# A change to a kernel

A Trainium2 kernel in raw Bass. Each change is traced through the code before it is run; then its result is given, and at the end why.

## The inputs

From the reference program:

~~~python
D_MODEL = 1024
BATCH = 1
SEQ = 256
DEPTH = 2
CONV_CH = D_MODEL // 4
CONV_WIDTH = 31
MOBA_HEADS = 4
MOBA_HEAD_DIM = D_MODEL // 16
MOBA_WIDTH = MOBA_HEADS * MOBA_HEAD_DIM
MOBA_BLOCK = 256
MOBA_TOPK = 3
MOBA_Q_CHUNK = 64
GLA_HEADS = 4
GLA_WIDTH = D_MODEL // 2
GLA_DV = GLA_WIDTH // GLA_HEADS
GLA_DK = GLA_DV // 2
GLA_GATE_RANK = 16
GLA_TAU = 16.0
GLA_CHUNK = 32
MIX_WIDTH = CONV_CH + MOBA_WIDTH + GLA_WIDTH
D_FF = 2816
FFN_CONV_WIDTH = 3
NORM_EPS = 1e-6
NEG_INF = -1e30
COL_A = 2 * CONV_CH
COL_B = 3 * MOBA_WIDTH
COL_C_Q = GLA_HEADS * GLA_DK
COL_C_K = GLA_HEADS * GLA_DK
COL_C_V = GLA_WIDTH
COL_C_G = GLA_GATE_RANK
COL_C_R = GLA_WIDTH
COL_C = COL_C_Q + COL_C_K + COL_C_V + COL_C_G + COL_C_R
IN_COLS = COL_A + COL_B + COL_C
CTX_LEN = 256
GRID_W = 64
HEAD_DIM = 64
N_HEADS = D_MODEL // HEAD_DIM
NA_HEADS = N_HEADS // 2
WA_HEADS = N_HEADS - NA_HEADS
WA_KV_HEADS = max(1, WA_HEADS // 4)
NA_KH = 8
NA_KW = 16
WA_WINDOW = 128
WA_BLOCK = 128
N_MOD = 9
def setup_inputs(seed=0):
    out = dict(first_inputs(seed))
    for name, value in second_inputs(seed + 1).items():
        if name != "x":
            out[name + "_2"] = value
    return out
def setup_inputs(seed=0):
    import zlib
    import numpy as np
    out = dict(_drawn_inputs(seed))
    spreads = {}
    factors = {'conv_b': 2.856,
     'conv_ln_b': 5.712,
     'ffn_conv_b': 2.914,
     'b_ada_2': 2.778,
     'norm_g_2': 8.0,
     'qk_norm_g_2': 8.0,
     'na_rpb_2': 8.0,
     'wa_sink_2': 8.0}
    for name, (base, spread) in spreads.items():
        noise = np.random.default_rng([zlib.crc32(name.encode()), seed]).standard_normal(out[name].shape)
        drawn = base * np.exp(spread * noise) if base else spread * noise
        out[name] = __import__('jax').numpy.asarray(drawn.astype(out[name].dtype))
    for name, factor in factors.items():
        out[name] = (out[name] * factor).astype(out[name].dtype)
    return out
~~~

## The kernel

This version passes the check below. Parts that the changes do not touch are left out, as marked.

~~~python
from contextlib import ExitStack
import numpy as np
import concourse.bass as bass
from concourse import mybir
F32 = mybir.dt.float32
F32R = mybir.dt.float32r
I32 = mybir.dt.int32
ALU = mybir.AluOpType
ACT = mybir.ActivationFunctionType
AX = mybir.AxisListType
P = 128
D = 1024
KT = D // P
SEQ = 256
CTX = 256
DEPTH = 2
# ... lines 17 to 21 left out
CHUNK = 32
NCH = SEQ // CHUNK
RING = 4
AHEAD = 3
UNIT = 1024
ADA_RING = 2
N_MOD = 9
MODS = N_MOD * KT
ADA_UNITS = DEPTH * MODS
EPS = 1e-6
LN_EPS = 1e-5
BIG = -1e30
MIX_COLS = 2832
G_COL = 2304
_par = {}
_n = 0
def _col(name, n):
    global _n
    _par[name] = _n
    _n += n
for _l in range(DEPTH):
    _col(f"mix_g{_l}", 8)
    _col(f"ffn_g{_l}", 8)
    _col(f"conv_w{_l}", 2 * TAPS)
    _col(f"conv_b{_l}", 2)
    _col(f"ln_g{_l}", 2)
    _col(f"ln_b{_l}", 2)
    _col(f"moba_g{_l}", 2)
    _col(f"gate_b{_l}", 2)
    _col(f"gla_g{_l}", 4)
    _col(f"ffn_conv{_l}", 16 * PAIRS)
    _col(f"norm_g{_l}", 24)
    _col(f"b_ada{_l}", MODS)
    _col(f"qk_g{_l}", 4)
    _col(f"sink{_l}", 8)
# ... lines 57 to 66 stand in the diff
class Stage:
    def __init__(self, kind, n_units, at, l=0, N=SEQ, blk=0, which=0, m0=0, pairs=0, ffn=0, gate=None, n=0,
                 last=False):
        self.kind, self.n_units = kind, n_units
        self.l, self.N, self.blk, self.which = l, N, blk, which
# ... lines 72 to 74 left out
        self.tok = at["tok"]
        self.h = at["h"]
        self.rs = at["rs"]
        self.sq = at["sq"]
        self.nm = at["nm"]
        self.ia = at["ia"]
# ... lines 81 to 87 stand in the diff
        self.i, self.tok, self.nk, self.scale = i, tok, nk, scale
        self.q, self.k, self.v, self.mask = q, k, v, mask
        self.sink, self.sinks, self.si = sink, sinks, si
        self.out, self.yi, self.dst = out, yi, dst
class Counter:
    def __init__(self):
# ... lines 94 to 112 stand in the diff
        for g in groups:
            add("up", units=4 * g, more=dict(tok=g, hid=g), l=l, N=N, blk=blk, m0=m0, pairs=g, ffn=which)
            add("down", units=2 * g, more=dict(tok=2), l=l, N=N, blk=blk, m0=m0, pairs=g, gate=gate, ffn=which)
            m0 += g
    def norm(l, N, blk, which):
        add("norm", more=dict(tok=1, h=8, rs=1, sq=1, nm=1), l=l, N=N, blk=blk, which=which)
    for l in range(DEPTH):
        norm(l, SEQ, 1, 0)
        add("in1", units=23, more=dict(tok=6, ia=1), l=l)
        add("att1", more=dict(tok=11, h=8, rs=3, sq=3, grp=4), l=l)
# ... lines 123 to 129 stand in the diff
        n2 = SEQ if last else SEQ + CTX
        add("mods", l=l)
        norm(l, SEQ + CTX, 2, 0)
        ffn(l, SEQ + CTX, 2, 0, 0)
        norm(l, SEQ + CTX, 2, 1)
        add("in2", units=18, more=dict(tok=5, ia=4), l=l, last=last)
        n = 4 * 2 * 2 * (n2 // SEQ)
        add("att2", more=dict(tok=1 + 4 + 8 + n, rs=1, grp=n, sunk=n // 2), l=l, last=last)
        add("out", units=8, more=dict(tok=2), l=l, N=n2, blk=2, gate=1)
        norm(l, n2, 2, 2)
# ... lines 140 to 142 left out
QB_ORDER = np.concatenate([np.arange(64) + 64 * h for t in range(4) for h in (t, t + 4)])
def bcast_last(ap, n):
    return ap.unsqueeze(2).to_broadcast([ap.shape[0], ap.shape[1], n])
def bcast_mid(ap, n):
    return ap.unsqueeze(1).to_broadcast([ap.shape[0], n, ap.shape[1]])
# ... lines 148 to 152 left out
def up_loop(eng, st, split, post):
    for j in range(4):
        split(st.u + j)
    def macro(k, more):
        for j in range(4):
            split(st.u + 4 * (1 + k) + j, more)
            post(j, st.tok + k, k + more)
    turns = (st.pairs - 1) // 2
    if turns > 1:
        with eng.Fori(0, turns) as i:
            for k in range(2):
                macro(k, 2 * i)
    else:
        for k in range(2 * turns):
            macro(k, 0)
    for k in range(2 * turns, st.pairs - 1):
# ... lines 169 to 171 left out
class Semaphores:
    def __init__(self, new):
        self.loaded = new("loaded")
        self.at_zero = new("at_zero")
        self.cond_ready = new("cond_ready")
        self.stored = new("stored")
# ... lines 178 to 184 stand in the diff
        self.stats = new("stats")
        self.var = new("var")
        self.log_var = new("log_var")
        self.rstd0 = new("rstd0")
        self.rstd = new("rstd")
# ... lines 190 to 230 left out
        self.mix_y = new("mix_y")
        self.mix_hi = new("mix_hi")
        self.dve_step = new("dve_step")
        self.qk_rb = new("qk_rb")
        self.roped = new("roped")
# ... lines 236 to 242 stand in the diff
        X = sb("X", [P, KT, 512])
        H_hi = sb("H_hi", [P, KT, 512], F32R)
        H_lo = sb("H_lo", [P, KT, 512], F32R)
        W_raw = sb("W_raw", [P, RING, UNIT])
# ... lines 247 to 259 stand in the diff
        R0 = sb("R0", [P, 112])
        T_ = sb("T_", [P, 112])
        RS = sb("RS", [P, 112])
        NM = sb("NM", [P, 2, 2])
# ... lines 264 to 270 stand in the diff
            size = 4 * int(np.prod(shape[1:]))
            assert off + size <= ARENA, (name, off, size)
            return nc.alloc_sbuf_tensor_at(name, shape, dt, offset=base + off)
        K = 1024
        HID_hi = at("HID_hi", 0, [P, 12 * 512], F32R)
        HID_lo = at("HID_lo", 24 * K, [P, 12 * 512], F32R)
        U = at("U", 48 * K, [P, 4, SEQ])
        SG = at("SG", 52 * K, [P, 2 * 512])
        HF = at("HF", 56 * K, [P, 2 * 512])
        SQ = at("SQ", 0, [P, KT, 512])
        TMP = at("TMP", 16 * K, [P, KT, 512])
        Q = at("Q", 0, [P, 8, 512])
        KM = at("KM", 16 * K, [P, 5, 512])
        V = at("V", 26 * K, [P, 4, 640])
        PR = at("PR", 36 * K, [P, 2, 2, 512])
        PTS = at("PTS", 44 * K, [P, 2, 2, 512])
        SQ2 = at("SQ2", 36 * K, [P, 13, 512])
        BT = at("BT", 52 * K, [P, 48, 64])
        ROT = at("ROT", 36 * K, [P, 5, SEQ])
        QG = at("QG", 4 * K, [P, 2, SEQ])
        KG = at("KG", 6 * K, [P, 2, SEQ])
        KD = at("KD", 8 * K, [P, 2, SEQ])
        OM = at("OM", 10 * K, [P, 2, SEQ])
        AC = at("AC", 12 * K, [P, 2, SEQ])
        SGM = at("SGM", 14 * K, [P, 2, SEQ])
        HC = at("HC", 52 * K, [P, 2, HALO + SEQ])
        GG = at("GG", 55 * K, [P, SEQ])
        VG = at("VG", 56 * K, [P, 2, 512])
        SR = at("SR", 60 * K, [P, 4, SEQ])
        ST = at("ST", 36 * K, [P, NCH, 2, P])
        EG = at("EG", 30 * K, [P, 2, SEQ])
        EN = at("EN", 32 * K, [P, 2, SEQ])
        ED = at("ED", 34 * K, [P, 2, SEQ])
        Z = at("Z", 20 * K, [P, 2, SEQ])
        LA = at("LA", 14 * K, [P, 2, SEQ])
# ... lines 306 to 312 stand in the diff
        def ps(tok):
            return psum[tok % 2]
        S = Semaphores(lambda name: ctx.enter_context(nc.semaphore(name)))
        raw_in, ada_in = S.raw_in, S.ada_in
        def con(name, n):
            o = _par["c_" + name]
            return CON[:, o:o + n]
        def par1(name, i=0, rows=slice(0, P)):
# ... lines 321 to 327 stand in the diff
            return GAIN[:, st.which, kt, half:half + 1]
        def shift_of(st, kt, half):
            return MOD[:, st.l, 3 * st.which * KT + kt, half:half + 1]
        def wait(eng, sem, value):
            if isinstance(value, int) and value <= 0:
                return
            eng.wait_ge(sem, value)
        def groups1(st):
            out = []
            causal = con("causal", 512)
            for t in range(2):
                for qt in range(2):
                    out.append(Group(
                        i=st.grp + len(out), tok=st.tok + 1 + len(out), nk=SEQ, scale=0.125,
                        q=Q[:, t, P * qt:P * qt + P], k=KM[:, t, 0:SEQ],
                        v=lambda h, kb, t=t: V[:, kb, 64 * (2 * t + h):64 * (2 * t + h) + 64],
                        mask=bcast_mid(causal[:, SEQ * qt:SEQ * qt + SEQ], 2), dst=OM[:, t, P * qt:P * qt + P]))
# ... lines 345 to 351 stand in the diff
                    for t in range(4):
                        n = len(out)
                        kt = 4 if wa else t
                        nk, k0 = (SEQ + CTX, 0) if qt < 2 else (CTX, SEQ)
                        g = Group(i=st.grp + n, tok=st.tok + 13 + n, yi=st.grp + n - 4 * DEPTH, nk=nk,
                                  q=Q[:, 4 * wa + t, P * qt:P * qt + P], k=KM[:, kt, k0:k0 + nk],
                                  v=lambda h, kb, k0=k0, v0=512 if wa else P * t:
                                  V[:, k0 // P + kb, v0 + 64 * h:v0 + 64 * h + 64],
                                  out=(slice(0, P), 4 * wa + t, slice(P * qt, P * qt + P)))
                        if wa:
                            o = _par[f"sink{st.l}"] + 2 * t
                            g.sinks = PAR[:, o:o + 2]
# ... lines 364 to 370 stand in the diff
                        out.append(g)
            return out
        def halves(N):
            return range(N // SEQ)
        block = ctx.enter_context(nc.Block())
        @block.sync
        def _(sp):
            sp.dma_start(X[:, :, 0:SEQ], xT).then_inc(S.loaded, 16)
            sp.dma_start(CON[:, :], const).then_inc(S.loaded, 16)
# ... lines 380 to 385 stand in the diff
            for u in range(RING):
                load(u, u, 0)
            full = TOTAL["u"] // RING
            with sp.Fori(1, full) as i:
                for j in range(RING):
                    load(j, i * RING + j, i * RING + j - RING + 1)
            for u in range(full * RING, TOTAL["u"]):
                load(u % RING, u, u - RING + 1)
            sp.wait_ge(S.evac, TOTAL["tok"])
            sp.dma_start(outT, X[:, :, 0:SEQ]).then_inc(S.stored, 16)
            sp.wait_ge(S.stored, 16)
        @block.gpsimd
        def _(pool):
# ... lines 399 to 408 stand in the diff
                pe.matmul(out, wl, xh, start=start, stop=False, skip_group_check=True)
                pe.matmul(out, wh, xl, start=False, stop=False, skip_group_check=True)
                return pe.matmul(out, wh, xh, start=False, stop=stop, skip_group_check=True)
            def open_token(tok):
                wait(pe, S.evac, tok - 1)
            def feat_unit(ub, m, tok, q, N, h_wait):
                slot = (ub) % RING
                pe.wait_ge(S.w_lo, ub + 1 + 4 * m)
                for t in range(2):
                    for k in range(4):
                        kt = 4 * (q % 2) + k
                        if h_wait is not None:
                            wait(pe, S.h_ready, h_wait(kt))
                        c = slice(256 * k + 128 * t, 256 * k + 128 * t + 128)
                        mm = three(ps(tok)[:, 2 * (q // 2) + t, 0:N], W_lo[:, slot, c], W_hi[:, slot, c],
                                   H_lo[:, kt, 0:N], H_hi[:, kt, 0:N], kt == 0, kt == KT - 1)
                mm.then_inc(S.units_done, 1)
            def feat_macro(ub, m, tok, N, h_wait=None):
                open_token(tok)
                for q in range(4):
                    feat_unit(ub + q, m, tok, q, N, h_wait if q < 2 else None)
            def token_macro(ub, tok, N, width):
                for q in range(2 * width):
                    slot = (ub + q) % RING
                    pe.wait_ge(S.w_lo, ub + q + 1)
                    for tt in range(N // P):
                        for k in range(4):
                            kt = 4 * (q % 2) + k
                            o = (q // 2) * 256
                            three_t(ps(tok)[:, tt, o:o + 256], kt, slice(P * tt, P * tt + P), slot,
# ... lines 439 to 441 left out
            def three_t(out, kt, tk, slot, w, start=None, stop=None):
                start = (kt == 0) if start is None else start
                stop = (kt == KT - 1) if stop is None else stop
                pe.matmul(out, H_lo[:, kt, tk], W_hi[:, slot, w], start=start, stop=False, skip_group_check=True)
                pe.matmul(out, H_hi[:, kt, tk], W_lo[:, slot, w], start=False, stop=False, skip_group_check=True)
                product.last = pe.matmul(out, H_hi[:, kt, tk], W_hi[:, slot, w], start=False, stop=stop,
                                         skip_group_check=True)
# ... lines 449 to 465 left out
            def norm(st):
# ... lines 467 to 469 left out
                pe.wait_ge(S.squared, st.sq + 1)
# ... lines 471 to 493 left out
            def scores(g):
                open_token(g.tok)
                for h in range(2):
                    b = slice(64 * h, 64 * h + 64)
                    mm = pe.matmul(ps(g.tok)[:, h, 0:g.nk], g.q[b], g.k[b], start=True, stop=True,
                                   skip_group_check=True)
# ... lines 500 to 507 left out
            def weighted(g):
                pe.wait_ge(S.probsT_sb, g.i + 1)
                for h in range(2):
                    n = g.nk // P
                    for kb in range(n):
                        mm = pe.matmul(ps(g.tok)[64 * h:64 * h + 64, 0, 0:P], g.v(h, kb),
                                       PTS[:, g.i % 2, h, P * kb:P * kb + P], start=(kb == 0), stop=(kb == n - 1),
                                       skip_group_check=True)
# ... lines 516 to 523 left out
            def att1(st):
# ... lines 525 to 565 left out
                for h in range(4):
                    b = slice(64 * (h % 2), 64 * (h % 2) + 64)
                    for tt in range(2):
                        o = (h // 2) * SEQ + tt * P
                        pe.matmul(ps(tok)[:, h % 2, o:o + P], VG[:, tt, P * h:P * h + P],
                                  AT[:, 4 * (h % 2) + 2 * tt + h // 2, :], start=True, stop=False,
                                  skip_group_check=True)
# ... lines 573 to 584 left out
                    mm = pe.matmul(ps(tok)[:, 2, 0:SEQ], con("mean256", 128), AC[:, t, :], start=(t == 0),
                                   stop=(t == 1), skip_group_check=True)
                mm.then_inc(S.mu, 1)
                pe.wait_ge(S.squared, st.sq + 1)
# ... lines 589 to 595 left out
                pe.wait_ge(S.squared, st.sq + 2)
# ... lines 597 to 604 left out
                pe.wait_ge(S.squared, st.sq + 3)
                stats(tok, [[SQA[:, 4 + t, P * tt:P * tt + P]] for t in range(4) for tt in range(2)],
                      con("ones", 1), 1)
                mm = spread(tok, st.rs + 2, [(ps(tok)[:, 1 + t // 2, SEQ * (t % 2) + P * tt:SEQ * (t % 2) + P * tt + P],
# ... lines 609 to 611 left out
            def out_proj(st):
# ... lines 613 to 616 left out
            def up(st):
# ... lines 618 to 622 left out
                open_token(st.tok)
# ... lines 624 to 626 left out
                if rest // 2 > 1:
                    with pe.Fori(0, rest // 2) as i:
# ... lines 629 to 636 left out
            def down(st):
                for hf in range(2):
                    tok = st.tok + hf
                    open_token(tok)
                    for j in range(st.pairs):
                        u = st.u + hf * st.pairs + j
                        pe.wait_ge(S.w_lo, u + 1)
                        pe.wait_ge(S.hid_ready, st.hid - st.pairs + j + 1)
                        for k in range(2):
                            for t in range(4):
                                c = slice(512 * k + P * t, 512 * k + P * t + P)
                                x = slice((2 * j + k) * st.N, (2 * j + k + 1) * st.N)
# ... lines 649 to 665 stand in the diff
                feat_macro(st.u, 0, st.tok, nq, hw)
                feat_macro(st.u + 4, 0, st.tok + 1, nq)
                feat_macro(st.u + 8, 0, st.tok + 2, 512)
                open_token(st.tok + 3)
                token_macro(st.u + 12, st.tok + 3, 512, 2)
                tok = st.tok + 4
                open_token(tok)
                for q in range(2):
                    u = st.u + 16 + q
                    pe.wait_ge(S.w_lo, u + 1)
                    for k in range(4):
                        kt = 4 * q + k
                        c = slice(256 * k, 256 * k + P)
                        three(ps(tok)[:, 0, :], W_lo[:, u % RING, c], W_hi[:, u % RING, c],
                              H_lo[:, kt, :], H_hi[:, kt, :], kt == 0, kt == KT - 1)
# ... lines 681 to 686 left out
            def att2(st):
                l, tok = st.l, st.tok
                nq = SEQ if st.last else 512
                open_token(tok)
                pe.wait_ge(S.in_act, st.ia)
                cols = qk_cols(st)
                stats(tok, [[SQ2[:, t, P * tt:P * tt + P]] for t, tt in cols], con("two", 2), 2)
                pe.wait_ge(S.rstd, st.rs + 1)
                for b, tiles in enumerate(((0, 4), (4, 8), (8, 12), (12, 13))):
                    tk = tok + 1 + b
                    open_token(tk)
                    for t in range(*tiles):
                        for tt in range((nq if t < 8 else 512) // P):
                            c = 2 * cols.index((t, tt))
                            for h in range(2):
                                mm = pe.matmul(ps(tk)[64 * h:64 * h + 64, t - tiles[0], P * tt:P * tt + P],
                                               RS[:, c + h:c + h + 1].to_broadcast([P, 64]), ident,
                                               start=True, stop=True, skip_group_check=True)
                    mm.then_inc(S.qk_rb, 1)
                tok += 5
                rp = _par[f"rpb{l}"]
                hot = _par["c_hot"]
                for b in range(8):
                    open_token(tok + b)
                    for j in range(8):
                        c2 = 8 * b + j
                        w = CON[0:64, hot + 63 - c2:hot + 191 - c2]
                        mm = pe.matmul(ps(tok + b)[:, 0, 48 * j:48 * j + 48], w, PAR[0:64, rp:rp + 48],
                                       start=True, stop=True, skip_group_check=True)
# ... lines 716 to 723 stand in the diff
                if st.kind in table:
                    table[st.kind](st)
        @block.scalar
        def _(act):
            def split(ub, m=0):
# ... lines 729 to 736 left out
            def rstd0(rs, n):
                act.wait_ge(S.var, rs + 1)
                act.activation(L_[:, 0:n], V_[:, 0:n], ACT.Ln).then_inc(S.log_var, 1)
                act.wait_ge(S.log_var, rs + 1)
                act.activation(R0[:, 0:n], L_[:, 0:n], ACT.Exp, scale=-0.5).then_inc(S.rstd0, 1)
            def norm(st):
                N = st.N
                wait(act, S.evac, st.tok)
                act.activation(SQ[:, :, 0:N], X[:, :, 0:N], ACT.Square).then_inc(S.squared, 1)
                rstd0(st.rs, N // P)
                if st.kind == "final":
# ... lines 748 to 750 left out
                for kt in range(KT):
                    act.wait_ge(S.scaled, 8 * st.nm + kt + 1)
# ... lines 753 to 760 left out
            def exps(g):
                act.wait_ge(S.negmax, g.i + 1)
                b = g.i % 2
                for h in range(2):
                    a = act.activation(PR[:, b, h, 0:g.nk], ps(g.tok)[:, h, 0:g.nk], ACT.Exp,
                                       bias=NM[:, b, h:h + 1], scale=g.scale, accum_out=SM[:, b, h:h + 1])
# ... lines 767 to 792 left out
            def in1(st):
# ... lines 794 to 800 left out
                act.activation(SR[:, :, :], ps(tok + 5)[:, :, 0:SEQ], ACT.Silu).then_inc(S.in_act, 1)
            def att1(st):
# ... lines 803 to 811 left out
                def decay():
                    act.wait_ge(S.gate_d, l + 1)
                    act.activation(EG[:, :, :], GS[:, :, :], ACT.Exp, scale=1.0 / 16).then_inc(S.gate_exps, 1)
                    act.activation(EN[:, :, :], GS[:, :, :], ACT.Exp, scale=-1.0 / 16).then_inc(S.gate_exps, 1)
# ... lines 816 to 831 left out
                act.activation(H_hi[:, 0:2, 0:SEQ], Y[:, 0:2, :], ACT.Copy).then_inc(S.mix_hi, 1)
                act.wait_ge(S.mix_y, 2 * l + 1)
                act.activation(H_hi[:, 2:4, 0:SEQ], Y[:, 2:4, :], ACT.Copy).then_inc(S.mix_hi, 1)
                act.wait_ge(S.mix_y, 2 * l + 2)
                act.activation(H_hi[:, 4:8, 0:SEQ], Y[:, 4:8, :], ACT.Copy).then_inc(S.mix_hi, 1)
# ... lines 837 to 839 left out
            def up(st):
                N = st.N
                if st.blk == 1:
                    def post(j, t, m):
                        if j == 0:
                            act.wait_ge(S.units_done, st.u + 4 + 4 * m)
                            o = _par[f"ffn_conv{st.l}"]
                            for b in range(4):
                                c = o + 4 * b + 16 * m
                                act.activation(U[:, b, :], ps(t)[:, b, 0:SEQ], ACT.Identity,
                                               scale=PAR[:, bass.ds(c + 2, 1)], bias=PAR[:, bass.ds(c + 3, 1)])\
                                   .then_inc(S.biased, 1)
                        if j == 1:
                            act.wait_ge(S.evac, st.tok + 1 + m)
                            act.activation(SG[:, 0:2 * SEQ], U[:, 0:2, :].rearrange("p a b -> p (a b)"), ACT.Silu)\
                               .then_inc(S.silued, 1)
                        if j == 2:
                            act.wait_ge(S.hid_f32, st.hid + m + 1)
                            act.activation(HID_hi[:, bass.ds(512 * m, 512)], HF[:, 0:512], ACT.Copy)\
                               .then_inc(S.hid_hi, 1)
                else:
                    def post(j, t, m):
                        if j == 0:
                            act.wait_ge(S.units_done, st.u + 4 + 4 * m)
                            act.activation(SG[:, 0:2 * N].rearrange("p (a b) -> p a b", a=2), ps(t)[:, 0:2, 0:N],
                                           ACT.Silu).then_inc(S.silued, 1)
                        if j == 2:
                            act.wait_ge(S.evac, st.tok + 1 + m)
                            act.activation(HID_hi[:, bass.ds(2 * N * m, 2 * N)], HF[:, 0:2 * N], ACT.Copy)\
# ... lines 869 to 883 left out
                done(u + 18)
                act.activation(SQ2[:, 12, :], ps(tok + 4)[:, 0, :], ACT.Square).then_inc(S.in_act, 1)
            def att2(st):
                rstd0(st.rs, 2 * len(qk_cols(st)))
# ... lines 888 to 895 stand in the diff
            for st in PLAN:
                if st.kind in table:
                    table[st.kind](st)
        @block.vector
        def _(dve):
# ... lines 901 to 908 left out
            def step(ins):
                count.steps += 1
                ins.then_inc(S.dve_step, 1)
                dve.wait_ge(S.dve_step, count.steps)
            def rstd(rs, src, n, size, eps):
                dve.wait_ge(S.stats, rs + 1)
                dve.tensor_scalar(V_[:, 0:n], src, 1.0 / size, eps, ALU.mult, ALU.add).then_inc(S.var, 1)
                dve.wait_ge(S.rstd0, rs + 1)
                step(dve.scalar_tensor_tensor(T_[:, 0:n], R0[:, 0:n], -0.5, R0[:, 0:n], ALU.mult, ALU.mult))
                step(dve.tensor_tensor(T_[:, 0:n], T_[:, 0:n], V_[:, 0:n], ALU.mult))
                dve.scalar_tensor_tensor(RS[:, 0:n], T_[:, 0:n], 1.5, R0[:, 0:n], ALU.add, ALU.mult)\
# ... lines 920 to 923 left out
            def norm(st):
# ... lines 925 to 927 left out
                rstd(st.rs, ps(tok)[:, 0, 0:N // P], N // P, D, EPS)
                dve.wait_ge(S.rstd_b, st.sq + 1)
                wait(dve, S.evac, st.tok)
                if st.kind == "final":
                    for kt in range(KT):
                        a = dve.scalar_tensor_tensor(X[:, kt, 0:N], X[:, kt, 0:N], par1("final_g", kt),
                                                     ps(tok)[:, 1, 0:N], ALU.mult, ALU.mult)
                    a.then_inc(S.evac, 1)
                    return
                for kt in range(KT):
# ... lines 938 to 943 left out
                for kt in range(KT):
                    dve.wait_ge(S.h_hi, 8 * st.nm + kt + 1)
# ... lines 946 to 956 left out
            def maxima(g):
# ... lines 958 to 965 left out
                else:
                    step(dve.tensor_reduce(NM[:, b, :], sc, AX.X, ALU.max, negate=True))
                    if g.sink is None:
                        dve.tensor_scalar(NM[:, b, :], NM[:, b, :], g.scale, None, ALU.mult).then_inc(S.negmax, 1)
# ... lines 970 to 1053 left out
            def att1(st):
# ... lines 1055 to 1058 left out
                for t in range(2):
                    b = par1(f"gate_b{l}", t)
                    dve.tensor_scalar(LA[:, t, :], lg[:, t, :], b, 0.0, ALU.add, ALU.min).then_inc(S.gate_min, 1)
# ... lines 1062 to 1072 left out
                def decay():
# ... lines 1074 to 1077 left out
                    dve.tensor_tensor(KG[:, :, :], KG[:, :, :], EN[:, :, :], ALU.mult).then_inc(S.gla_in, 1)
# ... lines 1079 to 1094 left out
                for c in range(NCH - 1):
                    for pair in range(2):
                        ds = ps(tok)[:, c % 4, (c // 4) * 256 + pair * 128:(c // 4) * 256 + pair * 128 + P]
                        dve.wait_ge(S.state, 16 * l + 2 * c + pair + 1)
                        e = CHUNK * c + CHUNK - 1
                        dve.scalar_tensor_tensor(ST[:, c + 1, pair, :], ST[:, c, pair, :], EG[:, pair, e:e + 1], ds,
                                                 ALU.mult, ALU.add).then_inc(S.state, 1)
# ... lines 1102 to 1112 left out
                dve.wait_ge(S.rstd_b, st.sq + 1)
# ... lines 1114 to 1120 left out
                dve.wait_ge(S.rstd_b, st.sq + 2)
# ... lines 1122 to 1128 left out
                dve.wait_ge(S.rstd_b, st.sq + 3)
# ... lines 1130 to 1143 left out
            def update(st, tok, m, end):
                done(end)
                dve.wait_ge(S.evac, tok)
                if st.blk == 1:
                    dve.tensor_tensor(X[:, 4 * m:4 * m + 4, 0:SEQ], ps(tok)[:, :, 0:SEQ],
                                      X[:, 4 * m:4 * m + 4, 0:SEQ], ALU.add).then_inc(S.evac, 1)
# ... lines 1150 to 1157 left out
            def out_proj(st):
# ... lines 1159 to 1163 left out
            def down(st):
# ... lines 1165 to 1170 left out
            def up(st):
                N = st.N
                if st.blk == 1:
                    def post(j, t, m):
                        if j == 0:
                            o = _par[f"ffn_conv{st.l}"]
                            for k in (1, 2):
                                for b in range(4):
                                    if k == 1:
                                        dve.wait_ge(S.biased, 4 * (st.hid) + 4 * m + b + 1)
                                    else:
                                        dve.wait_ge(S.conv1, 4 * (st.hid) + 4 * m + b + 1)
                                    c = o + 4 * b + 16 * m + 2 - k
                                    a = dve.scalar_tensor_tensor(U[:, b, k:SEQ], ps(t)[:, b, 0:SEQ - k],
                                                                 PAR[:, bass.ds(c, 1)], U[:, b, k:SEQ], ALU.mult, ALU.add)
# ... lines 1186 to 1188 left out
                        if j == 2:
                            dve.wait_ge(S.silued, st.hid + m + 1)
                            dve.tensor_tensor(HF[:, 0:512], SG[:, 0:512], U[:, 2:4, :].rearrange("p a b -> p (a b)"),
                                              ALU.mult).then_inc(S.hid_f32, 1)
                        if j == 3:
                            dve.wait_ge(S.hid_hi, st.hid + m + 1)
                            c = bass.ds(512 * m, 512)
                            dve.tensor_tensor(HID_lo[:, c], HF[:, 0:512], HID_hi.bitcast(F32)[:, c], ALU.subtract)\
                               .then_inc(S.hid_ready, 1)
                else:
                    def post(j, t, m):
                        if j == 1:
                            dve.wait_ge(S.silued, st.hid + m + 1)
                            wait(dve, S.hid_ready, st.hid + m)
                            dve.tensor_tensor(HF[:, 0:2 * N].rearrange("p (a b) -> p a b", a=2),
                                              SG[:, 0:2 * N].rearrange("p (a b) -> p a b", a=2),
                                              ps(t)[:, 2:4, 0:N], ALU.mult).then_inc(S.evac, 1)
                        if j == 3:
                            dve.wait_ge(S.hid_hi, st.hid + m + 1)
                            c = bass.ds(2 * N * m, 2 * N)
# ... lines 1209 to 1223 stand in the diff
                    g = bcast_last(PAR[:, o:o + 8], 2)
                    step(dve.tensor_scalar(GAIN[:, w, :, :], m9[:, 3 * w + 1, :, :], 1.0, None, ALU.add))
                    dve.tensor_tensor(GAIN[:, w, :, :], GAIN[:, w, :, :], g, ALU.mult)
                    a = dve.tensor_scalar(GATE[:, w, :, :], m9[:, 3 * w + 2, :, :], 1.0 if w == 1 else 0.5, None,
                                          ALU.mult)
                a.then_inc(S.gain_ready, 1)
            def in2(st):
                u, tok = st.u, st.tok
                nq = SEQ if st.last else 512
                for j in range(st.n_units + 1):
                    if j < st.n_units:
                        split(u + j)
                    if j in (4, 8, 12):
                        dve.wait_ge(S.in_act, st.ia + j // 4)
# ... lines 1238 to 1243 left out
                    if j == 18:
                        dve.wait_ge(S.in_act, st.ia + 4)
# ... lines 1246 to 1248 left out
            def att2(st):
# ... lines 1250 to 1253 left out
                rstd(st.rs, ps(tok)[:, 0, 0:n], n, 64, EPS)
                release(S.rstd, st.rs + 1)
                for b, (dst, gi, scale, w) in enumerate(((Q[:, 0:4, 0:nq], 0, 0.125, nq), (Q[:, 4:8, 0:nq], 2, 0.125, nq),
# ... lines 1257 to 1259 left out
                    if scale != 1.0:
                        step(dve.tensor_scalar(T_[:, 1:2], par1(f"qk_g{l}", gi), scale, None, ALU.mult))
# ... lines 1262 to 1264 left out
                    dve.scalar_tensor_tensor(dst, dst, gcol, ps(tok + 1 + b)[:, 0:k, 0:w], ALU.mult, ALU.mult)\
# ... lines 1266 to 1269 left out
                step(dve.stream_shuffle(ROT[:, 4, :], KM[:, 4, 0:SEQ], swap))
                cos, sin = con("cos", 256), con("sin", 256)
                dve.tensor_tensor(Q[:, 4:8, 0:SEQ], Q[:, 4:8, 0:SEQ], bcast_mid(cos, 4), ALU.mult)
                dve.tensor_tensor(KM[:, 4, 0:SEQ], KM[:, 4, 0:SEQ], cos, ALU.mult)
                step(dve.tensor_tensor(ROT[:, :, :], ROT[:, :, :], bcast_mid(sin, 5), ALU.mult))
                dve.tensor_tensor(Q[:, 4:8, 0:SEQ], Q[:, 4:8, 0:SEQ], ROT[:, 0:4, :], ALU.add)
                dve.tensor_tensor(KM[:, 4, 0:SEQ], KM[:, 4, 0:SEQ], ROT[:, 4, :], ALU.add).then_inc(S.roped, 1)
                tok += 5
                o = _par["c_colmask"]
                for b in range(8):
                    dve.wait_ge(S.bias_ps, 8 * l + b + 1)
                    src = ps(tok + b)[:, 0, 0:384].rearrange("p (c n) -> p n c", n=48)
                    dve.tensor_tensor(BT[:, :, 8 * b:8 * b + 8], src, bcast_mid(CON[:, o + 8 * b:o + 8 * b + 8], 48),
# ... lines 1283 to 1289 stand in the diff
                split(v - AHEAD)
            for st in PLAN:
                if st.kind in table:
                    table[st.kind](st)
def _constants():
    C_ = np.zeros((P, N_CONST), np.float32)
    def put(name, a):
        o = _par["c_" + name]
        a = a.reshape(a.shape[0], -1)
        C_[:a.shape[0], o:o + a.shape[1]] = a
    p = np.arange(P)
    put("ident", np.eye(P))
    put("ones", np.ones((P, 2)))
    put("mean256", np.full((P, P), 1.0 / 256))
    put("two", np.stack([p < 64, p >= 64], 1))
# ... lines 1305 to 1311 stand in the diff
    put("colmask", np.where((c2 >= c0) & (c2 < c0 + 16), 0.0, BIG))
    put("reset", np.tile(k[None] % CHUNK != 0, (P, 1)))
    inv = (np.float32(10000.0) ** (-np.arange(0, 32, 2, dtype=np.float32) / np.float32(32))).astype(np.float32)
    pos = np.stack([k // 64, k % 64]).astype(np.float32)
    ang = pos[(p % 64) // 32] * inv[p % 16][:, None]
    put("cos", np.cos(ang, dtype=np.float32))
    put("sin", np.where(p[:, None] % 32 < 16, -1, 1) * np.sin(ang, dtype=np.float32))
    hot = np.zeros((64, 191))
# ... lines 1320 to 1322 left out
    put("hot", hot)
    i, j = np.arange(P)[None], np.arange(P)[:, None]
    return C_, ((i // CHUNK == j // CHUNK) & (j <= i)).astype(np.int32)
def _columns(v):
    return v.reshape(-1, P).T
def _parameters(a):
    out = np.zeros((P, N_PAR), np.float32)
    def put(name, v):
        o = _par[name]
        out[:v.shape[0], o:o + v.shape[1]] = v
    for l in range(DEPTH):
        put(f"mix_g{l}", _columns(a["norm_mix_g"][l]))
        put(f"ffn_g{l}", _columns(a["norm_ffn_g"][l]))
        put(f"conv_w{l}", a["conv_w"][l].reshape(TAPS, 2, P).transpose(2, 0, 1).reshape(P, -1))
        for n, src in (("conv_b", "conv_b"), ("ln_g", "conv_ln_g"), ("ln_b", "conv_ln_b"), ("moba_g", "moba_out_g"),
                       ("gate_b", "gla_gate_b"), ("gla_g", "gla_out_g")):
            put(f"{n}{l}", _columns(a[src][l]))
        w = np.concatenate([a["ffn_conv_w"][l], a["ffn_conv_b"][l][None]])
        w = w.reshape(4, 2, PAIRS, 2, P).transpose(4, 2, 1, 3, 0)
        put(f"ffn_conv{l}", w.reshape(P, -1))
        put(f"norm_g{l}", _columns(a["norm_g_2"][l].reshape(-1)))
        put(f"b_ada{l}", _columns(a["b_ada_2"][l]))
        put(f"qk_g{l}", np.concatenate([a["qk_norm_g_2"][l].T] * 2))
        put(f"sink{l}", np.broadcast_to(a["wa_sink_2"][l][[0, 4, 1, 5, 2, 6, 3, 7]], (P, 8)))
        put(f"gate_w{l}", a["gla_gate_w"][l])
        r = a["na_rpb_2"][l].transpose(2, 0, 1)
        o = _par[f"rpb{l}"]
# ... lines 1350 to 1357 stand in the diff
    at = [0]
    def unit(block):
        n = block.shape[0] // P
        out[at[0]].reshape(P, n, UNIT // n)[:] = block.reshape(n, P, UNIT // n).transpose(1, 0, 2)
# ... lines 1362 to 1366 left out
    for st in PLAN:
# ... lines 1368 to 1379 left out
        if st.kind == "out":
            w = a["w_out" if st.blk == 1 else "w_out_2"][st.l]
            if st.blk == 2:
                w = np.concatenate([w[0:512], w[512:1024][QB_ORDER]])
            columns(w)
        if st.kind == "up":
# ... lines 1386 to 1389 left out
        if st.kind == "down":
# ... lines 1391 to 1394 left out
    return out.reshape(-1, UNIT)
def kernel(**inputs):
    import concourse.bacc as _bacc
    from concourse import mybir as _mybir
# ... lines 1399 to 1405 stand in the diff
        "wstream": _stream(a),
        "adastream": w_ada.reshape(-1, UNIT),
# ... lines 1408 to 1413 stand in the diff
    args = [nc.dram_tensor(n, v.shape, _mybir.dt.from_np(v.dtype), kind="ExternalInput").ap()
            for n, v in arrays.items()]
    args.append(nc.dram_tensor("outT", (P, KT, SEQ), F32, kind="ExternalOutput").ap())
    build_kernel(nc, *args)
    r = _run(nc, [arrays], core_ids=[0])
    got = r.results[0]["outT"]
    return np.ascontiguousarray(got.transpose(2, 1, 0).reshape(1, SEQ, D))
~~~

## The check

Each version is built for the chip and then run in the instruction-level simulator with its race detector on. The run must end, and the outputs must be finite and agree with the reference within bounds. A version can fail by a data race, a semaphore race, a deadlock, NaN or inf, wrong values, a read of memory that it has not written, or a refusal by the build. The simulator fills memory that was never written with NaN and refuses most reads of bytes that still belong to an earlier tile.

## Change 1, to the kernel above

~~~diff
--- before.py
+++ after.py
@@ -57,10 +57,9 @@
     _col(f"gate_w{_l}", 256)
     _col(f"rpb{_l}", 48)
 _col("final_g", 8)
-_col("cond", 16)
 N_PAR = _n
 _n = 0
-for _name, _k in (("ident", 128), ("ones", 2), ("mean256", 128), ("two", 2), ("causal", 512), ("band", 512),
+for _name, _k in (("ident", 128), ("ones", 2), ("mean256", 128), ("two", 2), ("causal", 512), ("band", 256),
                   ("colmask", 64), ("reset", 256), ("cos", 256), ("sin", 256), ("hot", 191)):
     _col("c_" + _name, _k)
 N_CONST = _n
@@ -81,7 +80,6 @@
         self.hid = at["hid"]
         self.grp = at["grp"]
         self.sunk = at["sunk"]
-        self.ada = at["ada"]
 class Group:
     def __init__(self, i, tok, nk, q, k, v, scale=1.0, mask=None, sink=None, sinks=None, si=0, out=None, yi=0,
                  dst=None):
@@ -94,19 +92,13 @@
         self.steps = 0
         self.last = None
 def make_plan():
-    c = dict(u=0, tok=0, h=0, rs=0, sq=0, nm=0, ia=0, hid=0, grp=0, sunk=0, ada=0)
+    c = dict(u=0, tok=0, h=0, rs=0, sq=0, nm=0, ia=0, hid=0, grp=0, sunk=0)
     stages = []
     def add(kind, units=0, more=(), **kw):
         stages.append(Stage(kind, units, c, **kw))
         c["u"] += units
         for name, n in dict(more).items():
             c[name] += n
-    def ada(n):
-        n = min(n, ADA_UNITS - c["ada"])
-        while n > 0:
-            k = min(n, 8, MODS - c["ada"] % MODS)
-            add("ada", more=dict(tok=1, ada=k), n=k)
-            n -= k
     def ffn(l, N, blk, which=0, gate=None):
         groups = [PAIRS] if N == SEQ else [6, 5]
         m0 = 0
@@ -123,7 +115,6 @@
         add("out", units=8, more=dict(tok=2), l=l, N=SEQ, blk=1)
         norm(l, SEQ, 1, 1)
         ffn(l, SEQ, 1)
-        ada(MODS)
     add("final", more=dict(tok=1, rs=1, sq=1), l=0, N=SEQ, blk=1)
     for l in range(DEPTH):
         last = l == DEPTH - 1
@@ -178,7 +169,7 @@
         self.w_hi = new("w_hi")
         self.w_lo = new("w_lo")
         self.units_done = new("units_done")
-        self.ada_used = new("ada_used")
+        self.mod_sums = new("mod_sums")
         self.evac = new("evac")
         self.gain_ready = new("gain_ready")
         self.squared = new("squared")
@@ -236,7 +227,7 @@
         self.bias_ps = new("bias_ps")
         self.raw_in = [new(f"raw_in{i}") for i in range(RING)]
         self.ada_in = [new(f"ada_in{i}") for i in range(ADA_RING)]
-def build_kernel(nc, xT, ctxT, wstream, adastream, par, const, imask, outT):
+def build_kernel(nc, xT, ctxT, wstream, adastream, par, const, imask, cond, outT):
     with ExitStack() as ctx:
         def sb(name, shape, dt=F32):
             return ctx.enter_context(nc.sbuf_tensor(name, shape, dt))
@@ -247,13 +238,14 @@
         W_hi = sb("W_hi", [P, RING, UNIT], F32R)
         W_lo = sb("W_lo", [P, RING, UNIT], F32R)
         A_raw = sb("A_raw", [P, ADA_RING, UNIT])
+        PROD = sb("PROD", [P, 1, UNIT])
         PAR = sb("PAR", [P, N_PAR])
         CON = sb("CON", [P, N_CONST])
         MASKI = sb("MASKI", [P, P], I32)
         MOD = sb("MOD", [P, DEPTH, MODS, 2])
         GAIN = sb("GAIN", [P, 3, KT, 2])
         GATE = sb("GATE", [P, 3, KT, 2])
-        SC = sb("SC", [P, KT, 2])
+        SC = sb("SC", [P, 2, D])
         AT = sb("AT", [P, 8, P])
         V_ = sb("V_", [P, 112])
         L_ = sb("L_", [P, 112])
@@ -264,7 +256,7 @@
         SM = sb("SM", [P, 2, 2])
         RI = sb("RI", [P, 2, 2])
         ES = sb("ES", [P, 2, 2])
-        ARENA = 72 * 1024
+        ARENA = 66 * 1024
         base = (nc.sbuf_base + 31) // 32 * 32
         arena = sb("arena", [P, ARENA // 4])
         def at(name, off, shape, dt=F32):
@@ -306,7 +298,7 @@
         GS = at("GS", 64 * K, [P, 2, SEQ])
         KDT = at("KDT", 44 * K, [P, 2, SEQ])
         OG = at("OG", 22 * K, [P, 4, SEQ])
-        Y = at("Y", 64 * K, [P, 8, SEQ])
+        Y = at("Y", 0, [P, 8, SEQ])
         TMPA = at("TMPA", 52 * K, [P, 2, SEQ])
         SQA = at("SQA", 44 * K, [P, 8, SEQ])
         psum = [ctx.enter_context(nc.psum_tensor(f"half{i}", [P, 4, 512], F32)) for i in range(2)]
@@ -321,7 +313,7 @@
             o = _par[name] + i
             return PAR[rows, o:o + 1]
         ident = con("ident", 128)
-        N_LOADS = 5
+        N_LOADS = 6
         def gain_of(st, kt, half):
             if st.blk == 1:
                 return par1(("mix_g", "ffn_g")[st.which] + str(st.l), kt)
@@ -345,7 +337,7 @@
             return out
         def groups2(st):
             out = []
-            band = con("band", 512)
+            window = con("causal", 512)[:, SEQ:2 * SEQ], con("band", 256)
             bias = BT[:, :, :].rearrange("p (h e) c -> p h (e c)", e=6)
             for qt in range(2 if st.last else 4):
                 for wa in range(2):
@@ -364,7 +356,7 @@
                             g.sink = lambda h, o=o: PAR[:, o + h:o + h + 1]
                             g.si = st.sunk + sum(x.sink is not None for x in out)
                             if qt < 2:
-                                g.mask = bcast_mid(band[:, SEQ * qt:SEQ * qt + SEQ], 2)
+                                g.mask = bcast_mid(window[qt], 2)
                         elif qt < 2:
                             e = 64 * (2 - 2 * qt)
                             g.mask = bias[:, 2 * t:2 * t + 2, e:e + SEQ]
@@ -380,6 +372,7 @@
             sp.dma_start(PAR[:, :], par).then_inc(S.loaded, 16)
             sp.dma_start(X[:, :, SEQ:512], ctxT).then_inc(S.loaded, 16)
             sp.dma_start(MASKI[:, :], imask).then_inc(S.loaded, 16)
+            sp.dma_start(SC[:, :, :], cond).then_inc(S.loaded, 16)
             def load(slot, unit, lo_needed):
                 wait(sp, S.w_lo, lo_needed)
                 sp.dma_start(W_raw[:, slot, :], wstream[bass.ds(unit * P, P), :]).then_inc(raw_in[slot], 16)
@@ -399,10 +392,29 @@
             for a in range(ADA_RING):
                 pool.dma_start(A_raw[:, a, :], adastream[P * a:P * a + P, :]).then_inc(ada_in[a], 16)
             pool.memset(AT[:, :, :], 0.0).then_inc(S.at_zero, 1)
-            with pool.Fori(1, ADA_UNITS // ADA_RING) as i:
-                for j in range(ADA_RING):
-                    pool.wait_ge(S.ada_used, i * ADA_RING + j - ADA_RING + 1)
-                    pool.dma_start(A_raw[:, j, :], adastream[bass.ds(i * ADA_RING * P + j * P, P), :]).then_inc(ada_in[j], 16)
+            sums = MOD[:, :, :, :].rearrange("p l t b -> p (l t b)")
+            def column_tile(slot, l, t, i, load):
+                pool.wait_ge(ada_in[slot], 16 * i)
+                for b in range(2):
+                    a = pool.scalar_tensor_tensor(PROD[:, 0, :], A_raw[:, slot, :], 1.0, SC[:, b, :], ALU.mult,
+                                                  ALU.mult, accum_out=sums[:, bass.ds(2 * MODS * l + 2 * t + b, 1)])
+                a.then_inc(S.mod_sums, 1)
+                if load is not None:
+                    n, row = load
+                    pool.wait_ge(S.mod_sums, n)
+                    pool.dma_start(A_raw[:, slot, :], adastream[row, :]).then_inc(ada_in[slot], 16)
+            pool.wait_ge(S.cond_ready, 1)
+            for l in range(DEPTH):
+                first = MODS // ADA_RING * l
+                turns = MODS // ADA_RING - (1 if l == DEPTH - 1 else 0)
+                with pool.Fori(0, turns) as i:
+                    for j in range(ADA_RING):
+                        t = i * ADA_RING + j
+                        column_tile(j, l, t, i + (first + 1),
+                                    (t + (MODS * l + 1), bass.ds((t + (MODS * l + ADA_RING)) * P, P)))
+                if l == DEPTH - 1:
+                    for j in range(ADA_RING):
+                        column_tile(j, l, MODS - ADA_RING + j, first + turns + 1, None)
         @block.tensor
         def _(pe):
             def three(out, wl, wh, xl, xh, start, stop):
@@ -649,17 +661,6 @@
                                 mm = three(ps(tok)[:, t, 0:st.N], W_lo[:, u % RING, c], W_hi[:, u % RING, c],
                                            HID_lo[:, x], HID_hi[:, x], j + k == 0, j == st.pairs - 1 and k == 1)
                         mm.then_inc(S.units_done, 1)
-            def ada(st):
-                open_token(st.tok)
-                if st.ada == 0:
-                    pe.wait_ge(S.cond_ready, 1)
-                for j in range(st.n):
-                    a = st.ada + j
-                    pe.wait_ge(ada_in[a % ADA_RING], 16 * (a // ADA_RING + 1))
-                    for kt in range(KT):
-                        mm = pe.matmul(ps(st.tok)[:, 0, 2 * j:2 * j + 2], A_raw[:, a % ADA_RING, P * kt:P * kt + P],
-                                       SC[:, kt, :], start=(kt == 0), stop=(kt == KT - 1), skip_group_check=True)
-                    mm.then_inc(S.ada_used, 1)
             def in2(st):
                 nq = SEQ if st.last else 512
                 hw = lambda kt: st.h - 8 + kt + 1
@@ -716,8 +717,7 @@
                     mm.then_inc(S.bias_ps, 1)
                 pe.wait_ge(S.roped, l + 1)
                 groups(groups2(st))
-            table = dict(norm=norm, in1=in1, att1=att1, out=out_proj, up=up, down=down, ada=ada, in2=in2, att2=att2,
-                         final=norm)
+            table = dict(norm=norm, in1=in1, att1=att1, out=out_proj, up=up, down=down, in2=in2, att2=att2, final=norm)
             pe.wait_ge(S.loaded, 16 * N_LOADS)
             pe.wait_ge(S.at_zero, 1)
             for st in PLAN:
@@ -888,8 +888,7 @@
                 groups(groups2(st))
             table = dict(norm=norm, final=norm, in1=in1, att1=att1, out=plain, down=plain, up=up, in2=in2, att2=att2)
             act.wait_ge(S.loaded, 16 * N_LOADS)
-            c = _par["cond"]
-            act.activation(SC[:, :, :].rearrange("p a b -> p (a b)"), PAR[:, c:c + 16], ACT.Silu)\
+            act.activation(SC[:, :, :], SC[:, :, :], ACT.Silu)\
                .then_inc(S.cond_ready, 1)
             for v in range(AHEAD):
                 split(v - AHEAD)
@@ -1209,15 +1208,11 @@
                             dve.tensor_tensor(HID_lo[:, c], HF[:, 0:2 * N], HID_hi.bitcast(F32)[:, c], ALU.subtract)\
                                .then_inc(S.hid_ready, 1)
                 up_loop(dve, st, split, post)
-            def ada(st):
-                dve.wait_ge(S.ada_used, st.ada + st.n)
-                l, a = divmod(st.ada, MODS)
-                o = _par[f"b_ada{l}"] + a
-                dve.tensor_tensor(MOD[:, l, a:a + st.n, :], ps(st.tok)[:, 0, 0:2 * st.n].rearrange(
-                    "p (a b) -> p a b", b=2), bcast_last(PAR[:, o:o + st.n], 2), ALU.add).then_inc(S.evac, 1)
             def mods(st):
                 l = st.l
-                dve.wait_ge(S.evac, st.tok)
+                dve.wait_ge(S.mod_sums, MODS * (l + 1))
+                o = _par[f"b_ada{l}"]
+                step(dve.tensor_tensor(MOD[:, l, :, :], MOD[:, l, :, :], bcast_last(PAR[:, o:o + MODS], 2), ALU.add))
                 m9 = MOD[:, l, :, :].rearrange("p (j k) b -> p j k b", j=N_MOD)
                 for w in range(3):
                     o = _par[f"norm_g{l}"] + 8 * w
@@ -1283,7 +1278,7 @@
                                       ALU.add).then_inc(S.evac, 1)
                 dve.wait_ge(S.evac, tok + 8)
                 groups(groups2(st))
-            table = dict(norm=norm, final=norm, in1=in1, att1=att1, out=out_proj, down=down, up=up, ada=ada,
+            table = dict(norm=norm, final=norm, in1=in1, att1=att1, out=out_proj, down=down, up=up,
                          mods=mods, in2=in2, att2=att2)
             dve.wait_ge(S.loaded, 16 * N_LOADS)
             for v in range(AHEAD):
@@ -1305,7 +1300,7 @@
     k = np.arange(SEQ)
     q = p[:, None, None] + P * np.arange(2)[None, :, None]
     put("causal", np.where(k[None, None] <= q, 0.0, BIG))
-    put("band", np.where(abs(k[None, None] - q) <= 128, 0.0, BIG))
+    put("band", np.where(k[None] >= p[:, None], 0.0, BIG))
     c = p[:, None] % 64
     c2 = np.arange(64)[None]
     c0 = np.clip(c - 8, 0, 48)
@@ -1350,8 +1345,6 @@
         for half in range(2):
             out[32 * half:32 * half + 31, o:o + 48] = r[:, :, 5 - half:11 - half].reshape(31, 48)
     put("final_g", _columns(a["final_g"]))
-    cond = np.stack([_columns(a["c_2"][0]), _columns(a["c_ctx_2"])], 2)
-    put("cond", cond.reshape(P, 16))
     return out
 def _stream(a):
     out = np.empty((TOTAL["u"], P, UNIT), np.float32)
@@ -1399,7 +1392,7 @@
     from concourse.bass_utils import run_bass_kernel_spmd as _run
     a = {n: np.asarray(v) for n, v in inputs.items()}
     const, imask = _constants()
-    w_ada = a["w_ada_2"].reshape(DEPTH, KT, P, MODS, P).transpose(0, 3, 2, 1, 4)
+    w_ada = a["w_ada_2"].reshape(DEPTH, D, MODS, P).transpose(0, 2, 3, 1)
     arrays = {
         "xT": a["x"][0].T.reshape(KT, P, SEQ).transpose(1, 0, 2),
         "ctxT": a["ctx_2"][0].T.reshape(KT, P, CTX).transpose(1, 0, 2),
@@ -1408,6 +1401,7 @@
         "par": _parameters(a),
         "const": const,
         "imask": imask,
+        "cond": np.broadcast_to(np.stack([a["c_2"][0], a["c_ctx_2"]]), (P, 2, D)),
     }
     arrays = {n: np.ascontiguousarray(v) for n, v in arrays.items()}
     nc = _bacc.Bacc("TRN2", target_bir_lowering=False, num_devices=1)
~~~

### Trace

1. Inventory, in diff order.
- `cond` leaves `_par`; `band` shrinks from 512 to 256 columns.
- `Stage.ada`, the `ada` counter and `ada(MODS)` go; block 1 loses nine tokens per layer.
- Semaphore `ada_used` becomes `mod_sums`. `build_kernel` gains `cond`.
- `PROD` [P,1,1024] is new; `SC` becomes [P,2,1024]; `ARENA` goes from 72 to 66 KiB; `Y` moves from 64K to 0.
- `N_LOADS` goes from 5 to 6, with a DMA into `SC`.
- `groups2` takes its mask from `window`.
- Pool computes the modulation sums into `MOD`; PE loses `ada`.
- ACT applies Silu to `SC` in place. DVE loses `ada`; `mods` waits on `mod_sums` and adds the bias.
- Host: new `band`, `w_ada` transpose and `cond` array.

2. Space, in bytes per partition.
- X, H_hi, H_lo: 3×16384 = 49152. W_raw, W_hi, W_lo: 49152. A_raw: 8192. Sum 106496.
- PROD 4096, SC 8192.
- PAR: 680 per layer if TAPS is 31 and PAIRS is 11, so 1368 columns, 5472 bytes.
- CON: 2307−256 = 2051 columns, 8204 bytes.
- MASKI 512, MOD 1152, GAIN and GATE 384, AT 4096.
- Five [P,112] buffers 2240; the four small ones 64. Arena 67584.
- The total is 208492. The Trainium skill's SBUF page leaves about 208 KiB, 212992 bytes, after the descriptor scratch. About 4500 bytes remain, so it fits.

3. Does every arena view fit in 66 KiB? GS ends at 64K+2K = 66K exactly. BT ends at 52K+12K, SR at 64K, SQ2 at 36K+26K, HID_lo at 48K. Y now ends at 8K. The assertion holds.

4. Does Y at 0 overwrite live data? Y[0:2] covers Q tile 0, Y[2:4] covers Q tile 1, Y[4:6] is QG and Y[6:8] is KG. The PE body of `att1` puts the `VG`/`AT` products before the `mean256` matmuls that end in `mm.then_inc(S.mu, 1)`, and only then waits for `squared, st.sq + 1`. DVE waits `S.rstd_b, st.sq + 1` before the normalisation tail. Matmuls complete in program order, so that wait covers earlier PE reads of Q, QG and KG. The Y-writing lines and the inter-chunk products are left out; the printed `mix_y` waits sit at the tail. After that, `norm` writes SQ at 0 only after `wait(act, S.evac, st.tok)`, which follows the out projection and so the use of Y. Nothing printed contradicts the move.

5. Token parity. Layer tokens in block 1 are 1+6+11+2+1+11+2 = 34, formerly 43. Every engine uses `ps(tok)` from the same plan, and 18 tokens fewer leave block 2 with its old parity. Layer 1 now has layer 0's parity. No engine still increments or waits for the removed tokens: PE `open_token`, DVE `evac` and the `ada_used` waits went together.

6. Loads. X, CON, PAR, X context, MASKI and SC make six, matching `16 * N_LOADS` = 96. ACT waits for 96 before Silu on `SC`; Pool waits `S.cond_ready, 1`. So SC is written, activated and then read in order.

7. Pool loop, layer 0: first=0, turns=36.
- Trip 0, slot 0: waits ada_in[0] ≥ 16, sums tile 0 into columns 0 and 1, `mod_sums` becomes 1, waits for 1, loads row tile 2.
- Slot 1: tile 1, `mod_sums` 2, loads tile 3.
- Trip 18, slot 0: t=36, needs ada_in 16·19, loads tile 38.
- Trip 35, slot 1: t=71, waits for 72, loads tile 73.

Layer 1: first=36, turns=35. Trip 0 needs 16·37, which is right, as the 37th load of slot 0 is tile 72. The last trip has t=69, waits 142 and loads 143. The tail uses 16·72 = 1152, the 72nd load, and `mod_sums` ends at 144. Each slot has one DMA in flight and its own semaphore, so no early meeting of the count.

8. May the refill overwrite A_raw while b=0 still reads it? Only b=1 increments. The skill's GPSIMD page says core k starts N+1 after finishing its share of N, and completion needs all cores. So b=1 complete implies b=0 complete.

9. PROD is written by both b without a wait. Each core rewrites its own 16 partitions in order, and no one reads PROD. The cited hazard concerns reading another core's partitions; none occurs. The two accumulations go to different MOD columns.

10. Is the operation legal on Pool? `scalar_tensor_tensor` with `accum_out` has all operands in SBUF, so the PSUM ban does not apply. Whether GpSimd takes an accumulator output, the Trainium skill does not say; the printed code shows `accum_out` only on ACT. This stays an open risk, together with the reduction being a plain sum.

11. `mods`. For l=0 DVE waits for 72: every column 0..143 is summed. The bias add touches MOD[:,0] while Pool writes MOD[:,1]: disjoint bytes. `step` waits before `m9` is read. For l=1 it waits for 144, the final value. The dropped `evac` wait guarded the ada sums. GAIN and GATE of layer 0 are rewritten only after the `step` wait behind the bias add, which also covers DVE's own earlier `norm` and `down` instructions, so their readers are finished.

12. Values. `w_ada` becomes [l, tile, output p, d], so row (72l+t)·128+p holds all d for output p; its dot with SC[p,b,:] matches the old matmul column. `np.stack` gives (2,1024) if `c_ctx_2` is flat; its shape is not printed. `scalar` 1.0 changes nothing.

13. Mask. For qt=0, |k−p| ≤ 128 with k ≤ 255 reduces to k ≤ p+128, which is causal's second half. For qt=1, |k−p−128| ≤ 128 reduces to k ≥ p, the new `band`. Both are 256 wide.

14. Weighing. Counts, rows, masks and space all close. The riskiest access is the A_raw refill behind the Pool sums, closed by `pool.wait_ge(S.mod_sums, n)`. What remains is a possible build refusal of the Pool accumulator, ranked above a detector complaint on PROD; neither rests on a printed line. The forecast is a pass.

Verdict before the run: it passes the check (chance of passing: 66 in 100).

### Result

The version was refused by the build.

~~~text
ValueError: I-183: Engine Pool is invalid for TensorScalarPtr instruction. Must be DVE. A scalar_tensor_tensor runs only on the Vector engine (DVE), and the compiler refuses the program. Use nc.vector.scalar_tensor_tensor
  line 1411, in kernel: build_kernel(nc, *args)
  line 390, in build_kernel: @block.gpsimd
  line 413, in _: column_tile(j, l, t, i + (first + 1),
  line 399, in column_tile: a = pool.scalar_tensor_tensor(PROD[:, 0, :], A_raw[:, slot, :], 1.0, SC[:, b, :], ALU.mult,
~~~

## Trying a fix

The message names the instruction itself: `pool.scalar_tensor_tensor` at line 399, reached from the `column_tile` call at 413, becomes TensorScalarPtr, which only DVE accepts. Step 10 doubted the accumulator output; the refusal covers the operation even without one. The change set it off by moving the modulation sums from PE matmuls to this Pool call, its only printed Pool use. A repair on Pool must supply 144 dot products of 1024 terms for two conditions, without that opcode. `tensor_tensor` is a Pool operation by the Trainium skill's GPSIMD page: two multiplies, two first folds, then nine joint folds from width 256 to 1 make 13 instructions. Each reads its predecessors' output, so each needs a completion wait. Keeping Pool preserves the change's division of work and the token plan.

~~~diff
--- before.py
+++ after.py
@@ -239,5 +239,5 @@
         W_lo = sb("W_lo", [P, RING, UNIT], F32R)
         A_raw = sb("A_raw", [P, ADA_RING, UNIT])
-        PROD = sb("PROD", [P, 1, UNIT])
+        PROD = sb("PROD", [P, 2, UNIT // 2])
         PAR = sb("PAR", [P, N_PAR])
         CON = sb("CON", [P, N_CONST])
@@ -315,4 +315,5 @@
         ident = con("ident", 128)
         N_LOADS = 6
+        SUM_STEPS = 13
         def gain_of(st, kt, half):
             if st.blk == 1:
@@ -394,13 +395,22 @@
             pool.memset(AT[:, :, :], 0.0).then_inc(S.at_zero, 1)
             sums = MOD[:, :, :, :].rearrange("p l t b -> p (l t b)")
-            def column_tile(slot, l, t, i, load):
+            def column_tile(slot, l, t, i, row):
                 pool.wait_ge(ada_in[slot], 16 * i)
-                for b in range(2):
-                    a = pool.scalar_tensor_tensor(PROD[:, 0, :], A_raw[:, slot, :], 1.0, SC[:, b, :], ALU.mult,
-                                                  ALU.mult, accum_out=sums[:, bass.ds(2 * MODS * l + 2 * t + b, 1)])
-                a.then_inc(S.mod_sums, 1)
-                if load is not None:
-                    n, row = load
-                    pool.wait_ge(S.mod_sums, n)
+                half = UNIT // 2
+                raw = A_raw[:, slot, :]
+                ops = [(PROD[:, :, :].rearrange("p a b -> p (a b)"), raw, SC[:, 0, :], ALU.mult),
+                       (raw, raw, SC[:, 1, :], ALU.mult),
+                       (PROD[:, 0, :], PROD[:, 0, :], PROD[:, 1, :], ALU.add),
+                       (PROD[:, 1, :], A_raw[:, slot, 0:half], A_raw[:, slot, half:UNIT], ALU.add)]
+                w = half // 2
+                while w > 1:
+                    ops.append((PROD[:, :, 0:w], PROD[:, :, 0:w], PROD[:, :, w:2 * w], ALU.add))
+                    w //= 2
+                ops.append((sums[:, bass.ds(2 * MODS * l + 2 * t, 2)], PROD[:, :, 0], PROD[:, :, 1], ALU.add))
+                assert len(ops) == SUM_STEPS
+                for n, (dst, x, y, op) in enumerate(ops):
+                    pool.tensor_tensor(dst, x, y, op).then_inc(S.mod_sums, 1)
+                    pool.wait_ge(S.mod_sums, SUM_STEPS * t + (SUM_STEPS * MODS * l + n + 1))
+                if row is not None:
                     pool.dma_start(A_raw[:, slot, :], adastream[row, :]).then_inc(ada_in[slot], 16)
             pool.wait_ge(S.cond_ready, 1)
@@ -412,5 +422,5 @@
                         t = i * ADA_RING + j
                         column_tile(j, l, t, i + (first + 1),
-                                    (t + (MODS * l + 1), bass.ds((t + (MODS * l + ADA_RING)) * P, P)))
+                                    bass.ds((t + (MODS * l + ADA_RING)) * P, P))
                 if l == DEPTH - 1:
                     for j in range(ADA_RING):
@@ -1211,5 +1221,5 @@
             def mods(st):
                 l = st.l
-                dve.wait_ge(S.mod_sums, MODS * (l + 1))
+                dve.wait_ge(S.mod_sums, SUM_STEPS * MODS * (l + 1))
                 o = _par[f"b_ada{l}"]
                 step(dve.tensor_tensor(MOD[:, l, :, :], MOD[:, l, :, :], bcast_last(PAR[:, o:o + MODS], 2), ALU.add))
~~~

Pool now issues only `tensor_tensor`, memset and DMAs, all operands in SBUF. Every fold waits for the previous one, and the refill follows the 13th wait of its tile. `mod_sums` reaches 936 after layer 0 and 1872 after layer 1, the counts `mods` awaits. `PROD` keeps its 4096 bytes. Risks are register use by 26 wait values per loop trip, the register-held two-column output, and a fault that the refusal hid, such as `Y` at 0 among left-out lines. A pass is likelier. Chance of passing: 77 in 100.

The patched version passed the check.

The run confirms that the build accepts the sums as `tensor_tensor` on Pool and that 1872 counts come out; it was not run on a chip. The patch cures the fault, giving up the fused multiply-and-sum. "Each reads its predecessors' output, so each needs a completion wait" is false. The second multiply reads only `raw` and `SC[:, 1, :]`, which no earlier step of its tile writes. The second fold reads `A_raw`, which the second multiply wrote, but not the output of the first fold just before it. Those two steps overwrite bytes that the step before them reads. The Trainium skill's GPSIMD page asks for a wait where a Pool instruction reads partitions that a different core wrote in the preceding one, and here each core stays on its own partitions. No run left out any of the waits between the steps, so none shows which of them the check needs. "All operands in SBUF" holds for `tensor_tensor` and memset, while the DMAs read `adastream` in DRAM. No other printed place needs mending.

## Why change 1 failed

The deciding rule is the build's own: this instruction belongs to the Vector engine, whatever its operands. Whether an accumulator output alone would be refused on Pool was not run. Before the change the rule was met because the modulation sums were PE matmuls into PSUM and DVE only added the bias; the printed `scalar_tensor_tensor` calls were all issued by `dve`.

On a chip. The build refuses this version, so no program exists and nothing reaches a chip.

The trace in hindsight. Step 10 asked the right question, "Is the operation legal on Pool?", but tested only PSUM access and the accumulator. The opcode itself was never questioned. The printed code had a clue: every other printed `scalar_tensor_tensor` is issued by `dve`, and Pool's only printed compute instruction before the change was `memset`. That could raise the doubt but not prove a refusal. Step 14 narrowed the risk to "the Pool accumulator", ranked it first among what remained and still forecast a pass.

Step 9 put the unwaited `PROD` rewrites down as harmless. No run tested that: the failing version was never built, and the patched version waits on `mod_sums` after every step. The space total of 208492 in step 2 recounts correctly on its stated assumptions for TAPS and PAIRS, and the patched `PROD` keeps its size.

To carry over. When a change moves arithmetic to another engine, check each opcode against that engine before its operands: here `scalar_tensor_tensor` is accepted only on DVE, while `tensor_tensor` was accepted on Pool.
